# Start-up loads of the first eight adaLN weight chunks: new staging buffers, half-chunk DMAs and their completion waits

A Trainium2 kernel in raw Bass, reviewed for correctness before it was run.

## The reference

~~~python
import math
import jax, jax.numpy as jnp
from jax import lax
import numpy as np
D_MODEL = 1024
BATCH = 1
SEQ = 256
DEPTH = 2
N_MIXERS = 2
N_HEADS = 8
HEAD_DIM = D_MODEL // N_HEADS
DIFF_HALF = HEAD_DIM // 2
MOBA_BLOCK = 256
MOBA_TOPK = 3
Q_BLOCK = 128
D_FF = -(-8 * D_MODEL // (3 * 256)) * 256
N_BUCKETS = 32
MAX_EXACT = N_BUCKETS // 2
MAX_DISTANCE = 2048
N_MOBA_LAYERS = (DEPTH + 1) // 2
N_DIFF_LAYERS = DEPTH // 2
RMS_EPS = 1e-6
NEG_INF = -1e30
def rms_norm(x, g):
    x32 = x.astype(jnp.float32)
    y = x32 * lax.rsqrt(jnp.mean(x32 * x32, axis=-1, keepdims=True) + RMS_EPS)
    return (y * g.astype(jnp.float32)).astype(x.dtype)
def t5_bucket(rel):
    n = jnp.maximum(rel, 0)
    nf = jnp.maximum(n, 1).astype(jnp.float32)
    large = MAX_EXACT + (jnp.log(nf / MAX_EXACT) / math.log(MAX_DISTANCE / MAX_EXACT)
                         * (N_BUCKETS - MAX_EXACT)).astype(jnp.int32)
    large = jnp.minimum(large, N_BUCKETS - 1)
    return jnp.where(n < MAX_EXACT, n, large)
def moba_attention(h, w_qkv, w_o, rel_table):
    B, S, _ = h.shape
    pad = (-S) % MOBA_BLOCK
    s_pad = S + pad
    nb = s_pad // MOBA_BLOCK
    nq = s_pad // Q_BLOCK
    k_sel_n = min(MOBA_TOPK, nb)
    q, k, v = jnp.split(h @ w_qkv, 3, axis=-1)
    def heads(t):
        t = t.reshape(B, S, N_HEADS, HEAD_DIM).transpose(0, 2, 1, 3)
        return jnp.pad(t, ((0, 0), (0, 0), (0, pad), (0, 0)))
    q = heads(q) * (HEAD_DIM ** -0.5)
    k, v = heads(k), heads(v)
    k_blk = k.reshape(B, N_HEADS, nb, MOBA_BLOCK, HEAD_DIM)
    v_blk = v.reshape(B, N_HEADS, nb, MOBA_BLOCK, HEAD_DIM)
    k_mean = jnp.mean(k_blk, axis=3)
    q_blocks = q.reshape(B, N_HEADS, nq, Q_BLOCK, HEAD_DIM).transpose(2, 0, 1, 3, 4)
    b_idx = jnp.arange(B)[:, None, None, None]
    h_idx = jnp.arange(N_HEADS)[None, :, None, None]
    table_t = rel_table.T
    def one_block(args):
        qb, qi = args
        q_pos = qi * Q_BLOCK + jnp.arange(Q_BLOCK)
        own = qi // (MOBA_BLOCK // Q_BLOCK)
        gate = jnp.einsum('bhqd,bhnd->bhqn', qb, k_mean).astype(jnp.float32)
        gate = jnp.where(jnp.arange(nb) < own, gate, NEG_INF)
        _, sel = lax.top_k(gate, k_sel_n)
        slot_valid = jnp.repeat(jnp.arange(k_sel_n) < own, MOBA_BLOCK)
        k_sel = k_blk[b_idx, h_idx, sel].reshape(B, N_HEADS, Q_BLOCK, k_sel_n * MOBA_BLOCK, HEAD_DIM)
        v_sel = v_blk[b_idx, h_idx, sel].reshape(B, N_HEADS, Q_BLOCK, k_sel_n * MOBA_BLOCK, HEAD_DIM)
        k_pos_sel = (sel[..., None] * MOBA_BLOCK + jnp.arange(MOBA_BLOCK)).reshape(
            B, N_HEADS, Q_BLOCK, k_sel_n * MOBA_BLOCK)
        bias_sel = table_t[h_idx, t5_bucket(q_pos[None, None, :, None] - k_pos_sel)]
        s_sel = jnp.einsum('bhqd,bhqkd->bhqk', qb, k_sel).astype(jnp.float32) + bias_sel.astype(jnp.float32)
        s_sel = jnp.where(slot_valid, s_sel, NEG_INF)
        k_own = lax.dynamic_slice_in_dim(k, own * MOBA_BLOCK, MOBA_BLOCK, axis=2)
        v_own = lax.dynamic_slice_in_dim(v, own * MOBA_BLOCK, MOBA_BLOCK, axis=2)
        k_pos_own = own * MOBA_BLOCK + jnp.arange(MOBA_BLOCK)
        rel_own = q_pos[:, None] - k_pos_own[None, :]
        bias_own = jnp.moveaxis(rel_table[t5_bucket(rel_own)], -1, 0)
        s_own = jnp.einsum('bhqd,bhkd->bhqk', qb, k_own).astype(jnp.float32) + bias_own[None].astype(jnp.float32)
        s_own = jnp.where(rel_own >= 0, s_own, NEG_INF)
        p = jax.nn.softmax(jnp.concatenate([s_sel, s_own], axis=-1), axis=-1).astype(v.dtype)
        n_sel = k_sel_n * MOBA_BLOCK
        return (jnp.einsum('bhqk,bhqkd->bhqd', p[..., :n_sel], v_sel)
                + jnp.einsum('bhqk,bhkd->bhqd', p[..., n_sel:], v_own))
    o = lax.map(one_block, (q_blocks, jnp.arange(nq)))
    o = o.transpose(1, 0, 3, 2, 4).reshape(B, s_pad, D_MODEL)[:, :S]
    return o @ w_o
def diff_attention(h, w_qkv, w_o, lam, subln_g, rel_table, layer_idx):
    B, S, _ = h.shape
    nq = S // Q_BLOCK
    lambda_init = 0.8 - 0.6 * math.exp(-0.3 * layer_idx)
    q, k, v = jnp.split(h @ w_qkv, 3, axis=-1)
    q = q.reshape(B, S, N_HEADS, 2, DIFF_HALF).transpose(0, 2, 3, 1, 4) * (DIFF_HALF ** -0.5)
    k = k.reshape(B, S, N_HEADS, 2, DIFF_HALF).transpose(0, 2, 3, 1, 4)
    v = v.reshape(B, S, N_HEADS, HEAD_DIM).transpose(0, 2, 1, 3)
    lam32 = lam.astype(jnp.float32)
    lam_full = (jnp.exp(jnp.sum(lam32[0] * lam32[1])) - jnp.exp(jnp.sum(lam32[2] * lam32[3]))
                + lambda_init)
    q_blocks = q.reshape(B, N_HEADS, 2, nq, Q_BLOCK, DIFF_HALF).transpose(3, 0, 1, 2, 4, 5)
    k_pos = jnp.arange(S)
    def one_block(args):
        qb, qi = args
        q_pos = qi * Q_BLOCK + jnp.arange(Q_BLOCK)
        rel = q_pos[:, None] - k_pos[None, :]
        bias = jnp.moveaxis(rel_table[t5_bucket(rel)], -1, 0)
        s = jnp.einsum('bhcqd,bhckd->bhcqk', qb, k).astype(jnp.float32) + bias[None, :, None].astype(jnp.float32)
        s = jnp.where(rel >= 0, s, NEG_INF)
        p = jax.nn.softmax(s, axis=-1)
        a = p[:, :, 0] - lam_full * p[:, :, 1]
        return jnp.einsum('bhqk,bhkd->bhqd', a.astype(v.dtype), v)
    o = lax.map(one_block, (q_blocks, jnp.arange(nq)))
    o = o.transpose(1, 2, 0, 3, 4).reshape(B, N_HEADS, S, HEAD_DIM)
    o = rms_norm(o, subln_g) * (1.0 - lambda_init)
    o = o.transpose(0, 2, 1, 3).reshape(B, S, D_MODEL)
    return o @ w_o
def swiglu(h, w_in, w_out):
    g, u = jnp.split(h @ w_in, 2, axis=-1)
    return (jax.nn.silu(g) * u) @ w_out
def first_inputs(seed: int = 0) -> dict:
    key = jax.random.key(seed)
    ks = jax.random.split(key, 16)
    f32 = jnp.float32
    D = D_MODEL
    return {
        "x": jax.random.normal(ks[0], (BATCH, SEQ, D), f32),
        "c": jax.random.normal(ks[1], (BATCH, D), f32),
        "rel_bias": 0.5 * jax.random.normal(ks[2], (N_BUCKETS, N_HEADS), f32),
        "ada_w": jax.random.normal(ks[3], (DEPTH, D, 6 * D), f32) * D ** -0.5,
        "ada_b": 0.01 * jax.random.normal(ks[4], (DEPTH, 6 * D), f32),
        "norm_g": 1.0 + 0.1 * jax.random.normal(ks[5], (DEPTH, 4, D), f32),
        "moba_w_qkv": jax.random.normal(ks[6], (N_MOBA_LAYERS, D, 3 * D), f32) * D ** -0.5,
        "moba_w_o": jax.random.normal(ks[7], (N_MOBA_LAYERS, D, D), f32) * D ** -0.5,
        "diff_w_qkv": jax.random.normal(ks[8], (N_DIFF_LAYERS, D, 3 * D), f32) * D ** -0.5,
        "diff_w_o": jax.random.normal(ks[9], (N_DIFF_LAYERS, D, D), f32) * D ** -0.5,
        "diff_lambda": 0.1 * jax.random.normal(ks[10], (N_DIFF_LAYERS, 4, DIFF_HALF), f32),
        "diff_subln_g": 1.0 + 0.1 * jax.random.normal(ks[11], (N_DIFF_LAYERS, HEAD_DIM), f32),
        "ffn_w_in": jax.random.normal(ks[12], (DEPTH, D, 2 * D_FF), f32) * D ** -0.5,
        "ffn_w_out": jax.random.normal(ks[13], (DEPTH, D_FF, D), f32) * D_FF ** -0.5,
    }
def first_block(x, c, rel_bias, ada_w, ada_b, norm_g, moba_w_qkv, moba_w_o, diff_w_qkv, diff_w_o,
              diff_lambda, diff_subln_g, ffn_w_in, ffn_w_out):
    c_act = jax.nn.silu(c)
    for i in range(DEPTH):
        mod = (c_act @ ada_w[i] + ada_b[i])[:, None, :]
        sh_a, sc_a, g_a, sh_f, sc_f, g_f = jnp.split(mod, 6, axis=-1)
        h = rms_norm(x, norm_g[i, 0]) * (1.0 + sc_a) + sh_a
        if i % N_MIXERS == 0:
            y = moba_attention(h, moba_w_qkv[i // 2], moba_w_o[i // 2], rel_bias)
        else:
            y = diff_attention(h, diff_w_qkv[i // 2], diff_w_o[i // 2], diff_lambda[i // 2],
                               diff_subln_g[i // 2], rel_bias, i)
        x = x + g_a * rms_norm(y, norm_g[i, 1])
        h = rms_norm(x, norm_g[i, 2]) * (1.0 + sc_f) + sh_f
        x = x + g_f * rms_norm(swiglu(h, ffn_w_in[i], ffn_w_out[i]), norm_g[i, 3])
    return x
DEPTH_2 = 1
D_MIX = D_MODEL
D_POOL = D_MIX // 2
D_LRU = D_MIX - D_POOL
POOL_WINDOWS = (2, 4, 8, 16)
N_POOL_GROUPS = len(POOL_WINDOWS)
POOL_GROUP_WIDTH = D_POOL // N_POOL_GROUPS
LRU_HEADS = 8
LRU_BLOCK = D_LRU // LRU_HEADS
CONV_WIDTH = 4
LRU_C = 8.0
D_FF_2 = 4 * D_MODEL
PLE_DIM = 256
D_IN_PROJ = D_POOL + D_LRU + D_LRU
def rms_norm_2(x, g):
    xf = x.astype(jnp.float32)
    y = xf * lax.rsqrt(jnp.mean(xf * xf, axis=-1, keepdims=True) + RMS_EPS)
    return (y * g.astype(jnp.float32)).astype(x.dtype)
def multiscale_pool_mixer(u, pool_w, pool_b, pool_scale):
    B, S, _ = u.shape
    ug = u.reshape(B, S, N_POOL_GROUPS, POOL_GROUP_WIDTH).astype(jnp.float32)
    csum = jnp.cumsum(ug, axis=1)
    t = jnp.arange(S)
    outs = []
    for g, w in enumerate(POOL_WINDOWS):
        c = csum[:, :, g]
        c_lag = jnp.pad(c, ((0, 0), (w, 0), (0, 0)))[:, :S]
        count = jnp.minimum(t + 1, w).astype(jnp.float32)
        outs.append((c - c_lag) / count[None, :, None] - ug[:, :, g])
    d = jnp.stack(outs, axis=2).astype(u.dtype)
    y = jnp.einsum('bsgc,gcd->bsgd', d, pool_w) + pool_b
    return y.reshape(B, S, D_POOL) * pool_scale
def causal_depthwise_conv(u, w, b):
    S = u.shape[1]
    upad = jnp.pad(u, ((0, 0), (CONV_WIDTH - 1, 0), (0, 0)))
    y = b
    for k in range(CONV_WIDTH):
        y = y + upad[:, k:k + S] * w[k]
    return y
def _linear_recurrence_combine(c1, c2):
    a1, b1 = c1
    a2, b2 = c2
    return a1 * a2, a2 * b1 + b2
def rg_lru(u, gate_a_w, gate_a_b, gate_x_w, gate_x_b, lru_L):
    B, S, W = u.shape
    uh = u.reshape(B, S, LRU_HEADS, LRU_BLOCK)
    r = jax.nn.sigmoid(jnp.einsum('bshi,hij->bshj', uh, gate_a_w) + gate_a_b).reshape(B, S, W)
    i = jax.nn.sigmoid(jnp.einsum('bshi,hij->bshj', uh, gate_x_w) + gate_x_b).reshape(B, S, W)
    log_a = LRU_C * r.astype(jnp.float32) * jax.nn.log_sigmoid(lru_L.astype(jnp.float32))
    a = jnp.exp(log_a)
    mult = jnp.sqrt(-jnp.expm1(2.0 * log_a))
    is_first = (jnp.arange(S) == 0)[None, :, None]
    mult = jnp.where(is_first, 1.0, mult)
    b = mult * (i * u).astype(jnp.float32)
    _, h = lax.associative_scan(_linear_recurrence_combine, (a, b), axis=1)
    return h.astype(u.dtype)
def second_inputs(seed: int = 0) -> dict:
    key = jax.random.key(seed)
    ks = jax.random.split(key, 24)
    f32 = jnp.float32
    nrm = lambda k, shape, scale: jax.random.normal(k, shape, f32) * scale
    gain = lambda k, shape: 1.0 + 0.05 * jax.random.normal(k, shape, f32)
    L = DEPTH_2
    rad = jnp.sqrt(jax.random.uniform(ks[12], (L, D_LRU), f32, 0.9 ** 2, 0.999 ** 2))
    lru_L = jnp.log(rad) - jnp.log1p(-rad)
    return {
        "x": jax.random.normal(ks[0], (BATCH, SEQ, D_MODEL), f32),
        "p": jax.random.normal(ks[1], (DEPTH_2, BATCH, SEQ, PLE_DIM), f32),
        "norm_mix_g": gain(ks[2], (L, D_MODEL)),
        "w_in": nrm(ks[3], (L, D_MODEL, D_IN_PROJ), D_MODEL ** -0.5),
        "pool_w": nrm(ks[4], (L, N_POOL_GROUPS, POOL_GROUP_WIDTH, POOL_GROUP_WIDTH), POOL_GROUP_WIDTH ** -0.5),
        "pool_b": nrm(ks[5], (L, N_POOL_GROUPS, POOL_GROUP_WIDTH), 0.01),
        "pool_scale": gain(ks[6], (L, D_POOL)),
        "conv_w": nrm(ks[7], (L, CONV_WIDTH, D_LRU), CONV_WIDTH ** -0.5),
        "conv_b": nrm(ks[8], (L, D_LRU), 0.01),
        "gate_a_w": nrm(ks[9], (L, LRU_HEADS, LRU_BLOCK, LRU_BLOCK), LRU_BLOCK ** -0.5),
        "gate_a_b": nrm(ks[10], (L, LRU_HEADS, LRU_BLOCK), 0.01),
        "gate_x_w": nrm(ks[11], (L, LRU_HEADS, LRU_BLOCK, LRU_BLOCK), LRU_BLOCK ** -0.5),
        "gate_x_b": nrm(ks[13], (L, LRU_HEADS, LRU_BLOCK), 0.01),
        "lru_L": lru_L,
        "w_out": nrm(ks[14], (L, D_MIX, D_MODEL), D_MIX ** -0.5),
        "norm_mlp_g": gain(ks[15], (L, D_MODEL)),
        "w_up": nrm(ks[16], (L, D_MODEL, D_FF_2), D_MODEL ** -0.5),
        "w_down": nrm(ks[17], (L, D_FF_2, D_MODEL), D_FF_2 ** -0.5),
        "norm_ple_g": gain(ks[18], (L, D_MODEL)),
        "w_ple_gate": nrm(ks[19], (L, D_MODEL, D_MODEL), D_MODEL ** -0.5),
        "b_ple_gate": nrm(ks[20], (L, D_MODEL), 0.01),
        "w_ple_proj": nrm(ks[21], (L, PLE_DIM, D_MODEL), PLE_DIM ** -0.5),
        "norm_final_g": gain(ks[22], (D_MODEL,)),
    }
def second_block(x, p, norm_mix_g, w_in, pool_w, pool_b, pool_scale, conv_w, conv_b,
              gate_a_w, gate_a_b, gate_x_w, gate_x_b, lru_L, w_out, norm_mlp_g,
              w_up, w_down, norm_ple_g, w_ple_gate, b_ple_gate, w_ple_proj, norm_final_g):
    h = x
    for l in range(DEPTH_2):
        z = rms_norm_2(h, norm_mix_g[l])
        proj = z @ w_in[l]
        u_pool = proj[..., :D_POOL]
        u_lru = proj[..., D_POOL:D_POOL + D_LRU]
        u_gate = proj[..., D_POOL + D_LRU:]
        y_pool = multiscale_pool_mixer(u_pool, pool_w[l], pool_b[l], pool_scale[l])
        xb = causal_depthwise_conv(u_lru, conv_w[l], conv_b[l])
        y_lru = rg_lru(xb, gate_a_w[l], gate_a_b[l], gate_x_w[l], gate_x_b[l], lru_L[l])
        y_lru = y_lru * jax.nn.gelu(u_gate)
        h = h + jnp.concatenate([y_pool, y_lru], axis=-1) @ w_out[l]
        z = rms_norm_2(h, norm_mlp_g[l])
        h = h + jnp.square(jax.nn.relu(z @ w_up[l])) @ w_down[l]
        z = rms_norm_2(h, norm_ple_g[l])
        gate = jax.nn.sigmoid(z @ w_ple_gate[l] + b_ple_gate[l])
        h = h + gate * (p[l] @ w_ple_proj[l])
    return rms_norm_2(h, norm_final_g)
def setup_inputs(seed=0):
    out = dict(first_inputs(seed))
    for name, value in second_inputs(seed + 1).items():
        if name != "x":
            out[name + "_2"] = value
    return out
def reference(
    x, c, rel_bias, ada_w, ada_b, norm_g, moba_w_qkv, moba_w_o, diff_w_qkv, diff_w_o,
    diff_lambda, diff_subln_g, ffn_w_in, ffn_w_out, p_2, norm_mix_g_2, w_in_2, pool_w_2,
    pool_b_2, pool_scale_2, conv_w_2, conv_b_2, gate_a_w_2, gate_a_b_2, gate_x_w_2, gate_x_b_2,
    lru_L_2, w_out_2, norm_mlp_g_2, w_up_2, w_down_2, norm_ple_g_2, w_ple_gate_2, b_ple_gate_2,
    w_ple_proj_2, norm_final_g_2,
):
    x = first_block(
        x, c, rel_bias, ada_w, ada_b, norm_g, moba_w_qkv, moba_w_o, diff_w_qkv, diff_w_o,
        diff_lambda, diff_subln_g, ffn_w_in, ffn_w_out,
    )
    return second_block(
        x, p_2, norm_mix_g_2, w_in_2, pool_w_2, pool_b_2, pool_scale_2, conv_w_2, conv_b_2,
        gate_a_w_2, gate_a_b_2, gate_x_w_2, gate_x_b_2, lru_L_2, w_out_2, norm_mlp_g_2, w_up_2,
        w_down_2, norm_ple_g_2, w_ple_gate_2, b_ple_gate_2, w_ple_proj_2, norm_final_g_2,
    )
_drawn_inputs = setup_inputs
def setup_inputs(seed=0):
    import zlib
    import numpy as np
    out = dict(_drawn_inputs(seed))
    spreads = {}
    factors = {'pool_b_2': 8.0,
     'pool_scale_2': 3.873,
     'conv_b_2': 8.0,
     'gate_a_b_2': 64.0,
     'gate_x_b_2': 64.0,
     'norm_ple_g_2': 36.693,
     'b_ple_gate_2': 200.0}
    for name, (base, spread) in spreads.items():
        noise = np.random.default_rng([zlib.crc32(name.encode()), seed]).standard_normal(out[name].shape)
        drawn = base * np.exp(spread * noise) if base else spread * noise
        out[name] = __import__('jax').numpy.asarray(drawn.astype(out[name].dtype))
    for name, factor in factors.items():
        out[name] = (out[name] * factor).astype(out[name].dtype)
    return out
~~~

## The kernel before

This version passed the check below.

Parts that the change does not touch are left out, as marked.

~~~python
import math
from contextlib import ExitStack
import numpy as np
import concourse.bass as bass
from concourse import mybir
F32 = mybir.dt.float32
F32R = mybir.dt.float32r
BF16 = mybir.dt.bfloat16
ACT = mybir.ActivationFunctionType
ALU = mybir.AluOpType
AX_X = mybir.AxisListType.X
P = 128
D = 1024
KT = D // P
S = 256
ST = S // P
DEPTH = 2
HEADS = 8
HD = D // HEADS
HALF = HD // 2
D_FF = -(-8 * D // (3 * 256)) * 256
N_BUCKETS = 32
MAX_EXACT = N_BUCKETS // 2
MAX_DISTANCE = 2048
EPS = 1e-6
NEG_INF = -1e30
LAMBDA_INIT = 0.8 - 0.6 * math.exp(-0.3 * 1)
D_MIX_HALF = D // 2
CT = D_MIX_HALF // P
POOL_WINDOWS = (2, 4, 8, 16)
MAX_WINDOW = max(POOL_WINDOWS)
CONV = 4
LRU_C = 8.0
LRU_BLOCK = 64
D_FF_2 = 4 * D
PLE = 256
RING = 3
SLAB = 2048
PAIRS = HEADS // 2
FF_CHUNKS = D_FF // 256
UP_CHUNKS = D_FF_2 // 256
PER_LAYER = 3 * PAIRS + KT // 2 + 3 * FF_CHUNKS
ATTN = [l * PER_LAYER for l in range(DEPTH)]
OPROJ = [a + 3 * PAIRS for a in ATTN]
FFN = [o + KT // 2 for o in OPROJ]
MIX_IN = DEPTH * PER_LAYER
MIX_OUT = MIX_IN + 6
MLP = MIX_OUT + 4
PLE_PROJ = MLP + 2 * UP_CHUNKS
PLE_GATE = PLE_PROJ + 1
N_SLABS = PLE_GATE + 4
SH_A, SC_A, G_A, SH_F, SC_F, G_F = range(6)
ADA_RING = 3
FLIP_BANKS = [4, 5, 6, 7, 3, 2]
MISC = 3
FF_ACC = [4, 5, 6, 7]
PROJ_BANKS = [1, 2, 4, 5]
OP_ACC = [sorted({0, 1, 2, 4, 7} - {(a + 3 * PAIRS - 1) % RING}) for a in ATTN]
ROW_C = 6 * DEPTH * KT
R_NORM, R_MIX, R_MLP, R_PLE, R_FINAL, R_PLE_B, R_CONV_W, R_CONV_B, R_GA_B = 0, 64, 72, 80, 88, 96, 104, 120, 124
N_VECTORS = 14
N_LATE = 6
LRUC_STEPS = 17
R_GX_B, R_L, R_POOL_B, R_POOL_S, R_SUBLN = 0, 4, 8, 12, 16
class Slab:
    def __init__(self, first, stride=0, i=0):
        self.first, self.stride, self.i = first, stride, i
    def __add__(self, k):
        return Slab(self.first + k, self.stride, self.i)
    @property
    def place(self):
        return self.first % RING
    @property
    def turn(self):
        return self.first // RING + (self.stride // RING) * self.i if self.stride else self.first // RING
    def plus(self, k):
        return self.first + k + self.stride * self.i if self.stride else self.first + k
def bucket(n):
    if n < MAX_EXACT:
        return n
    f = np.float32
    large = MAX_EXACT + int(np.log(f(n) / f(MAX_EXACT)) / f(math.log(MAX_DISTANCE / MAX_EXACT))
                            * f(N_BUCKETS - MAX_EXACT))
    return min(large, N_BUCKETS - 1)
def bucket_runs():
    runs, j = [], 0
    while j < S:
# ... lines 88 to 91 left out
        j = e
    return runs
def build(nc, x, c, rel_bias, ada_w, ada_b, norm_g, moba_w_qkv, moba_w_o, diff_w_qkv, diff_w_o, diff_lambda,
          diff_subln_g, ffn_w_in, ffn_w_out, p_2, norm_mix_g_2, w_in_2, pool_w_2, pool_b_2, pool_scale_2,
          conv_w_2, conv_b_2, gate_a_w_2, gate_a_b_2, gate_x_w_2, gate_x_b_2, lru_L_2, w_out_2, norm_mlp_g_2,
          w_up_2, w_down_2, norm_ple_g_2, w_ple_gate_2, b_ple_gate_2, w_ple_proj_2, norm_final_g_2, out):
    V, A, T, G = nc.vector, nc.scalar, nc.tensor, nc.gpsimd
    ds = bass.ds
    LINE = 3 * P
    line_dram = nc.dram_tensor("bias_line", (HEADS, LINE), F32, kind="Internal").ap()
    with ExitStack() as ctx:
        def sb(name, shape, dt=F32):
            return ctx.enter_context(nc.sbuf_tensor(name, shape, dt))
        def sem(name):
            return ctx.enter_context(nc.semaphore(name))
        raw = sb("raw", [P, RING, SLAB])
        w_hi = sb("w_hi", [P, RING, SLAB], F32R)
        w_lo = sb("w_lo", [P, RING, SLAB], F32R)
        ada_raw = sb("ada_raw", [P, ADA_RING, 2, D])
        ada_sum = sb("ada_sum", [P, 3, D])
        xt = sb("xt", [P, KT, S])
        y = sb("y", [P, KT, S])
# ... lines 114 to 121 left out
        hid_lo = sb("hid_lo", [P, 2, S], F32R)
        qkv = sb("qkv", [P, 3, 2, S])
        bias = sb("bias", [P, HEADS, LINE])
        prob = sb("prob", [P, 4, LINE])
        pt = sb("pt", [P, 2, LINE])
        tabA = sb("tabA", [P, P])
# ... lines 128 to 153 left out
        inv_t = sb("inv_t", [P, MAX_WINDOW])
        lruc = sb("lruc", [P, 8, CT])
        rowsA, rowsB, rowsC = (hid[:].rearrange("p a b -> p (a b)")[:, n * P:(n + 1) * P] for n in range(3))
        def hidden_parts(chunk):
            at = slice(4 + 2 * (chunk - 1), 6 + 2 * (chunk - 1))
            return (hid_hi[:], hid_lo[:]) if chunk == 0 else (o_hi[:, at], o_lo[:, at])
        ada_hi, ada_lo = (o[:].rearrange("p a b -> p (a b)")[:, 0:D] for o in (o_hi, o_lo))
        small_w = qkv[:].rearrange("p a b c -> p (a b c)").rearrange("p (g t d) -> p g t d", g=3, t=CT)
        p_in = pt[:, :, 0:PLE]
        PADC = CONV - 1
        ul = prob[:].rearrange("p a b -> p (a b)")[:, 0:CT * (PADC + S)].rearrange("p (t s) -> p t s", t=CT)
        flat = ada_raw[:].rearrange("p a b c -> p (a b c)")
        view = lambda n: flat[:, n * CT * S:(n + 1) * CT * S].rearrange("p (t s) -> p t s", t=CT)
        xb, gate_r, gate_i, a_t, th, mult = (view(n) for n in range(6))
        bias_flat = bias[:].rearrange("p a b -> p (a b)")
        lru_h = bias_flat[:, 0:CT * S].rearrange("p (t s) -> p t s", t=CT)
        gelu_t = bias_flat[:, CT * S:2 * CT * S].rearrange("p (t s) -> p t s", t=CT)
        pool_d = bias_flat[:, 2 * CT * S:3 * CT * S].rearrange("p (t s) -> p t s", t=CT)
        PADW = MAX_WINDOW
        asum = ada_sum[:].rearrange("p a b -> p (a b)")
        win = [asum[:, n * 1280:n * 1280 + CT * (PADW + S)].rearrange("p (t s) -> p t s", t=CT) for n in range(2)]
        up = y[:].rearrange("p a b -> p (a b)")[:, 0:CT * (PADW + S)].rearrange("p (t s) -> p t s", t=CT)
        proj = bias[:].rearrange("p a b -> p (a b)")[:, 0:KT * S].rearrange("p (t s) -> p t s", t=KT)
        gate = silu_g
        out_tok = ada_raw[:, 0]
        x_tok = y[:].rearrange("p a b -> p (a b)").rearrange("p (t d) -> p t d", t=ST)
        ps = ctx.enter_context(nc.psum_tensor("ps", [P, 8, 512], F32))
        def acc(banks, t):
            return ps[:, banks[t // 2], (t % 2) * S:(t % 2) * S + S]
        slab_loaded = [sem(f"slab_loaded_{i}") for i in range(RING)]
        slab_hi, slab_lo, slab_done = sem("slab_hi"), sem("slab_lo"), sem("slab_done")
        first_mods = [sem(f"first_mods_{i}") for i in range(6)]
        ada_loaded = [sem(f"ada_loaded_{i}") for i in range(ADA_RING)]
        ada_acc, ada_reduced, mod_ready, gain_ready = (
            sem(n) for n in ("ada_acc", "ada_reduced", "mod_ready", "gain_ready"))
        c_pair_ready = sem("c_pair_ready")
        ada_hi_ready, ada_lo_ready = sem("ada_hi_ready"), sem("ada_lo_ready")
        rows_loaded, x_loaded = sem("rows_loaded"), sem("x_loaded")
        rowsA_loaded = sem("rowsA_loaded")
        ident_step, const_ready, diag_zero = sem("ident_step"), sem("const_ready"), sem("diag_zero")
        tab_turned, tab_ready, c_ready = sem("tab_turned"), sem("tab_ready"), sem("c_ready")
        rel_turned, rel_ready, line_zero, line_ready, line_stored, bias_loaded = (
            sem(n) for n in ("rel_turned", "rel_ready", "line_zero", "line_ready", "line_stored", "bias_loaded"))
        x_turned, x_ready, x_pool_ready, y_gained = (
            sem(n) for n in ("x_turned", "x_ready", "x_pool_ready", "y_gained"))
        sq_ready, sq_used, rms_ready, rstd_ready = (
            sem(n) for n in ("sq_ready", "sq_used", "rms_ready", "rstd_ready"))
# ... lines 201 to 215 left out
            sem(n) for n in ("mix_out", "conv_step", "gates_done", "gates_out", "lru_exp",
                             "lru_step", "lru_mult", "lru_scan"))
        pads_zero, pool_step, pool_done, pool_mm, pool_out, gelu_ready, lru_ready = (
            sem(n) for n in ("pads_zero", "pool_step", "pool_done", "pool_mm", "pool_out", "gelu_ready",
                             "lru_ready"))
        mix_hi, mix_ready = sem("mix_hi"), sem("mix_ready")
        p_turned, p_hi_ready, p_lo_ready = (sem(n) for n in ("p_turned", "p_hi_ready", "p_lo_ready"))
        proj_out, gate_scaled, gate_out, gate_mixed = (
            sem(n) for n in ("proj_out", "gate_scaled", "gate_out", "gate_mixed"))
        final_ready, final_turned, rms_turned, stored = (
            sem(n) for n in ("final_ready", "final_turned", "rms_turned", "stored"))
        out_act, out_dve, lru_in, inv_ready, rel_loaded, late_loaded = (
            sem(n) for n in ("out_act", "out_dve", "lru_in", "inv_ready", "rel_loaded", "late_loaded"))
        lam_loaded, bias_turned, bias_ready = sem("lam_loaded"), sem("bias_turned"), sem("bias_ready")
        def first_mod_place(m):
            if 3 <= m < 6:
                return raw[:, m - 3].rearrange("p (k n) -> p k n", k=2), first_mods[m % 6]
            return ada_raw[:, (m + 1) % ADA_RING], first_mods[m % 6]
        def wait_x(engine, update, b):
            if 1 <= update <= 4:
                if b < 2:
                    engine.wait_ge(x_pool_ready, 2 * (update - 1) + b + 1)
                else:
                    engine.wait_ge(x_ready, 2 + 2 * update + b - 1)
            else:
                engine.wait_ge(x_ready, (4 * update if update == 0 else 4 * update - 8) + b + 1)
        def cols(w, start):
            return w.rearrange("(k p) n -> p k n", p=P)[:, :, ds(start, 256)]
        def rows(w, j):
            return w.rearrange("(j k p) n -> p j k n", p=P, k=2)[:, ds(j, 1)].rearrange("p j k n -> p (j k) n")
        w_qkv = [moba_w_qkv[0], diff_w_qkv[0]]
        w_o = [moba_w_o[0], diff_w_o[0]]
        as_cols = lambda t: t.rearrange("p (k n) -> p k n", k=KT)
        as_rows = lambda t: t.rearrange("p (k n) -> p k n", k=2)
        def row_tiles(v):
            return v.rearrange("(t p) -> t p", p=P)
        block = ctx.enter_context(nc.Block())
        @block.sync
        def _(sp):
            def load(n, src, by_rows):
                if n.stride or n.first >= RING:
                    sp.wait_ge(slab_lo, n.plus(1 - RING))
                else:
                    sp.wait_ge(ada_acc, 2 * (n.first + 4))
                place = raw[:, n.place]
                sp.dma_start(as_rows(place) if by_rows else as_cols(place), src)\
                    .then_inc(slab_loaded[n.place], 16)
            sp.dma_start(rowsA[0:ROW_C, :], ada_b.rearrange("l (t p) -> (l t) p", p=P)).then_inc(rowsA_loaded, 16)
            sp.dma_start(rowsA[ROW_C:ROW_C + KT, :], row_tiles(c[0])).then_inc(rowsA_loaded, 16)
            sp.dma_start(rel_rows[:], rel_bias).then_inc(rel_loaded, 16)
            def first_mod(m):
                buffer, done = first_mod_place(m)
                if m >= 6:
                    sp.wait_ge(ada_acc, 2 * (m - 5))
                sp.dma_start(buffer, rows(ada_w[0][:, ds(m // 4 * D, D)], m % 4)).then_inc(done, 16)
            first_mod(0)
            first_mod(1)
            sp.dma_start(x_tok, x[0].rearrange("(t p) d -> p t d", p=P)).then_inc(x_loaded, 16)
            for m in range(2, 6):
                first_mod(m)
            vectors = (
                (rowsB, R_NORM, 4 * DEPTH * KT, norm_g.rearrange("l n (t p) -> (l n t) p", p=P)),
                (rowsB, R_MIX, KT, row_tiles(norm_mix_g_2[0])), (rowsB, R_MLP, KT, row_tiles(norm_mlp_g_2[0])),
                (rowsB, R_PLE, KT, row_tiles(norm_ple_g_2[0])), (rowsB, R_FINAL, KT, row_tiles(norm_final_g_2)),
                (rowsB, R_PLE_B, KT, row_tiles(b_ple_gate_2[0])),
                (rowsB, R_CONV_W, CONV * CT, conv_w_2[0].rearrange("k (t p) -> (k t) p", p=P)),
                (rowsB, R_CONV_B, CT, row_tiles(conv_b_2[0])),
                (rowsB, R_GA_B, CT, gate_a_b_2[0].rearrange("(t h) d -> t (h d)", h=2)),
                (rowsC, R_GX_B, CT, gate_x_b_2[0].rearrange("(t h) d -> t (h d)", h=2)),
                (rowsC, R_L, CT, row_tiles(lru_L_2[0])), (rowsC, R_POOL_B, CT, pool_b_2[0]),
                (rowsC, R_POOL_S, CT, row_tiles(pool_scale_2[0])), (rowsC, R_SUBLN, 1, diff_subln_g),
            )
            assert len(vectors) == N_VECTORS
            for dst, r, n, src in vectors:
                sp.dma_start(dst[r:r + n, :], src).then_inc(rows_loaded, 16)
            first_mod(6)
            first_mod(7)
            for l in range(DEPTH):
                for t in range(3):
                    load(Slab(ATTN[l] + t), cols(w_qkv[l], t * D), False)
                with sp.Fori(1, PAIRS) as j:
                    for t in range(3):
                        load(Slab(ATTN[l] + t, 3, j), cols(w_qkv[l], j * 256 + t * D), False)
                for j in range(KT // 2):
                    load(Slab(OPROJ[l] + j), rows(w_o[l], j), True)
                load(Slab(FFN[l]), cols(ffn_w_in[l], 0), False)
                load(Slab(FFN[l] + 1), cols(ffn_w_in[l], D_FF), False)
                with sp.Fori(0, FF_CHUNKS - 1) as j:
                    n = Slab(FFN[l] + 2, 3, j)
                    load(n, cols(ffn_w_in[l], j * 256 + 256), False)
                    load(n + 1, cols(ffn_w_in[l], j * 256 + (D_FF + 256)), False)
                    load(n + 2, rows(ffn_w_out[l], j), True)
                load(Slab(FFN[l] + 3 * FF_CHUNKS - 1), rows(ffn_w_out[l], FF_CHUNKS - 1), True)
                if l == 0:
                    sp.dma_start(lam_in[:], bass.AP(diff_lambda.tensor, 0, [[0, P], [HALF, 4], [1, HALF]]))\
                        .then_inc(lam_loaded, 16)
            sp.wait_ge(diag_zero, 1)
            late = [(p_in, p_2[0, 0].rearrange("(t p) d -> p t d", p=P)),
                    (small_w[:, 2], pool_w_2[0].rearrange("g c d -> c g d"))]
            for g, w in enumerate((gate_a_w_2, gate_x_w_2)):
                for hh in range(2):
                    at = slice(hh * LRU_BLOCK, (hh + 1) * LRU_BLOCK)
                    late.append((small_w[at, g, :, at], w[0].rearrange("(t h) i j -> h i t j", h=2)[hh]))
            assert len(late) == N_LATE
            for dst, src in late:
                sp.dma_start(dst, src).then_inc(late_loaded, 16)
            for s, col in enumerate((512, 768, 0, 256, 1024, 1280)):
                load(Slab(MIX_IN + s), cols(w_in_2[0], col), False)
            for j in range(KT // 2):
                load(Slab(MIX_OUT + j), rows(w_out_2[0], j), True)
            load(Slab(MLP), cols(w_up_2[0], 0), False)
            with sp.Fori(0, (UP_CHUNKS - 1) // 3) as i:
                for c3 in range(3):
                    n = Slab(MLP + 1 + 2 * c3, 6, i)
                    load(n, cols(w_up_2[0], i * 768 + 256 * (c3 + 1)), False)
                    load(n + 1, rows(w_down_2[0], i * 3 + c3), True)
            load(Slab(MLP + 2 * UP_CHUNKS - 1), rows(w_down_2[0], UP_CHUNKS - 1), True)
            load(Slab(PLE_PROJ), rows(w_ple_proj_2[0], 0), True)
            for j in range(4):
                load(Slab(PLE_GATE + j), cols(w_ple_gate_2[0], 256 * j), False)
            for t in range(ST):
                sp.wait_ge(out_act, t + 1)
                sp.wait_ge(out_dve, t + 1)
                sp.dma_start(out[0, t * P:(t + 1) * P, :], out_tok[:, t]).then_inc(stored, 16)
            sp.wait_ge(stored, 16 * ST)
        @block.gpsimd
        def _(pool):
            def load_ada(l, kp, col, place, need):
                pool.wait_ge(ada_acc, need)
                pool.dma_start(ada_raw[:, place], rows(ada_w[l][:, ds(col, D)], kp)).then_inc(ada_loaded[place], 16)
            G.memset(ident[:], 0.0).then_inc(ident_step, 1)
            pool.wait_ge(ident_step, 1)
            G.affine_select(out=ident[:], in_=ident[:], compare_op=ALU.not_equal, fill=1.0, base=0,
                            pattern=[[-1, P]], channel_multiplier=1).then_inc(ident_step, 1)
            G.memset(flip[:], 0.0).then_inc(ident_step, 1)
            pool.wait_ge(ident_step, 3)
            G.affine_select(out=flip[:], in_=flip[:], compare_op=ALU.not_equal, fill=1.0, base=1 - P,
                            pattern=[[1, P]], channel_multiplier=1).then_inc(ident_step, 1)
            G.memset(line[:], NEG_INF).then_inc(line_zero, 1)
            pool.wait_ge(line_zero, 1)
            pool.wait_ge(rel_ready, 1)
            for a, b, k in bucket_runs():
                last = G.tensor_copy(line[:, a:b], rel_t[:, k:k + 1].to_broadcast([HEADS, b - a]))
            last.then_inc(line_ready, 1)
            pool.wait_ge(line_ready, 1)
            pool.dma_start(line_dram, line[:]).then_inc(line_stored, 16)
            pool.wait_ge(line_stored, 16)
            for first, at, width in ((0, 0, S), (P, S, P)):
                src = bass.AP(line_dram.tensor, first, [[1, P], [LINE, HEADS], [1, width]])
                pool.dma_start(bias[:, :, at:at + width], src).then_inc(bias_loaded, 16)
            for t in range(MAX_WINDOW):
                last = G.memset(inv_t[:, t:t + 1], 1.0 / (t + 1))
            last.then_inc(inv_ready, 1)
            with pool.Fori(0, PAIRS) as j:
                for c3 in range(3):
                    load_ada(0, j, (G_A + c3) * D, c3, j * 6 + 2 * (8 + c3 - 2))
            def add_y_pairs(i):
                for b in range(2):
                    pair = slice(2 * b, 2 * b + 2)
                    pool.wait_ge(y_scaled, 4 * i + b + 1)
                    G.tensor_tensor(xt[:, pair], xt[:, pair], y[:, pair], ALU.add).then_inc(x_pool_ready, 1)
            for m in range(20, 24):
                load_ada(0, m % 4, G_F * D, (m + 1) % 3, 2 * (m - 2))
            add_y_pairs(0)
            with pool.Fori(0, 5) as i:
                for kp in range(4):
                    load_ada(1, kp, i * D, (kp + 1) % 2, i * 8 + 2 * (24 + kp - 1))
            add_y_pairs(1)
            with pool.Fori(0, PAIRS) as j:
                load_ada(1, j, G_F * D, 2, j * 2 + 2 * 44)
            pool.wait_ge(o_ready, DEPTH * PAIRS)
            G.memset(qkv[:], 0.0).then_inc(diag_zero, 1)
            add_y_pairs(2)
            add_y_pairs(3)
        @block.tensor
        def _(pe):
            def three(out_ap, hi_s, lo_s, hi_m, lo_m, start, stop):
                T.matmul(out_ap, hi_s, hi_m, start=start, stop=False, skip_group_check=True)
                T.matmul(out_ap, hi_s, lo_m, start=False, stop=False, skip_group_check=True)
                return T.matmul(out_ap, lo_s, hi_m, start=False, stop=stop, skip_group_check=True)
            def col_slab(n, h_base=None, norm=None):
                pe.wait_ge(slab_lo, n.plus(1))
                wh, wl = as_cols(w_hi[:, n.place]), as_cols(w_lo[:, n.place])
                for k in range(KT):
                    if h_base is not None:
                        pe.wait_ge(h_ready, h_base + k + 1)
                    for o in range(2):
                        cs = slice(o * P, o * P + P)
                        last = three(ps[:, n.place, o * S:(o + 1) * S], wh[:, k, cs], wl[:, k, cs],
                                     h_hi[:, k], h_lo[:, k], k == 0 and o == 0, k == KT - 1)
                    if k == KT - 1:
                        last.then_inc(slab_done, 1)
                    if norm is not None and k in (3, 5, 7):
                        sum_pair(norm, (k - 3) // 2, y)
                if norm is not None:
                    sum_pair(norm, 3, y)
            def v_slab(n):
                pe.wait_ge(slab_lo, n.plus(1))
                wh, wl = as_cols(w_hi[:, n.place]), as_cols(w_lo[:, n.place])
                for k in range(KT):
                    for t in range(ST):
                        ts = slice(t * P, t * P + P)
                        last = three(ps[:, n.place, t * 256:(t + 1) * 256], h_hi[:, k, ts], h_lo[:, k, ts],
                                     wh[:, k], wl[:, k], k == 0 and t == 0, k == KT - 1)
                last.then_inc(slab_done, 1)
            def row_slab(n, banks, hi, lo, first, final, norm=None, meanwhile=None):
                pe.wait_ge(slab_lo, n.plus(1))
                wh, wl = as_rows(w_hi[:, n.place]), as_rows(w_lo[:, n.place])
                for t in range(KT):
                    cs = slice(t * P, t * P + P)
# ... lines 426 to 430 left out
                    if final and t % 2 == 1 and t < KT - 1:
                        last.then_inc(acc_done, 1)
                        if norm is not None and t > 1:
                            sum_pair(norm, t // 2 - 1)
                last.then_inc(slab_done, 1)
                if norm is not None:
                    sum_pair(norm, 2)
                    sum_pair(norm, 3)
            def sum_pair(norm, b, squares=None):
                pe.wait_ge(sq_ready, 4 * norm + b + 1)
                for o in range(2):
                    tile = sq[:, b % 2, o] if squares is None else squares[:, 2 * b + o]
                    last = T.matmul(ps[:, MISC, 0:S], ones[:], tile, start=b == 0 and o == 0,
                                    stop=b == 3 and o == 1, skip_group_check=True)
# ... lines 445 to 448 left out
            def reduce_mods(bank, slots, first=0):
                for s in range(first, slots):
                    for t in range(KT):
                        last = T.matmul(ps[:, bank, s * KT + t:s * KT + t + 1], ada_sum[:, s, t * P:(t + 1) * P],
                                        ones[:, 0:1], start=True, stop=True)
                last.then_inc(ada_reduced, 1)
# ... lines 455 to 482 left out
            pe.wait_ge(rel_ready, 1)
            pe.wait_ge(ada_acc, 2 * 4)
            reduce_mods(1, 1)
            pe.wait_ge(tab_ready, 3)
            pe.wait_ge(ada_acc, 2 * 8)
            reduce_mods(0, 2, 1)
            pe.wait_ge(ident_step, 4)
# ... lines 490 to 497 left out
            for l in range(DEPTH):
# ... lines 499 to 558 left out
                for j in range(KT // 2):
                    if j == 2:
                        turn_probs(pairs, (5, 6))
                        attend(pairs)
                        if l == 0:
                            pe.wait_ge(ada_acc, 2 * 20)
                            reduce_mods(5, 3)
                        else:
                            pe.wait_ge(ada_acc, 2 * 48)
                            reduce_mods(5, 1)
                            head_squares(PAIRS)
# ... lines 570 to 589 left out
                if l == 0:
                    pe.wait_ge(ada_acc, 2 * 24)
                    reduce_mods(MISC, 1)
                with pe.Fori(0, (FF_CHUNKS - 1) // 2) as i:
# ... lines 594 to 685 left out
        def _(act):
            def split_hi(n):
                if n.first >= N_SLABS:
                    return
                act.wait_ge(slab_loaded[n.place], n.turn * 16 + 16)
                if n.stride or n.first >= RING:
                    act.wait_ge(slab_done, n.plus(1 - RING))
                A.activation(w_hi[:, n.place], raw[:, n.place], ACT.Copy).then_inc(slab_hi, 1)
            def norm(k, src, wait, after=None):
                A.preload_act_table(ACT.Sqrt)
# ... lines 696 to 760 left out
            for l in range(DEPTH):
# ... lines 762 to 789 left out
                def pair(j, n, first):
# ... lines 791 to 796 left out
                    act.wait_ge(slab_done, n.plus(2))
                    A.activation(qkv[:, 1], ps[:, (n + 1).place], ACT.Copy).then_inc(qkv_out, 1)
                    if l == 0 and first:
                        bias_out(range(3, 6))
# ... lines 801 to 807 left out
                    act.wait_ge(slab_done, n.plus(3))
                    A.activation(qkv[:, 2], ps[:, (n + 2).place], ACT.Copy).then_inc(qkv_out, 1)
                    if l and not first:
                        heads_hi(j, ds(2 * j - 2, 2))
# ... lines 812 to 828 left out
                def gated(n):
                    act.wait_ge(slab_done, n.plus(1))
                    A.activation(silu_g[:], ps[:, n.place], ACT.Silu).then_inc(silu_ready, 1)
                def hidden_hi(chunk, parts):
                    act.wait_ge(hid_ready, chunk)
# ... lines 834 to 840 left out
                with act.Fori(0, (FF_CHUNKS - 1) // 2) as i:
                    for c2 in range(2):
# ... lines 843 to 846 left out
                        if l == 0 and c2 == 1:
                            act.wait_ge(ada_acc, i * 8 + 2 * 28)
                            act.wait_ge(ada_reduced, i + 4)
                            A.activation(ada_hi, ada_sum[:, 0], ACT.Copy).then_inc(ada_hi_ready, 1)
                        split_hi(n + 4)
                        hidden_hi(i * 2 + (FF_CHUNKS * l + c2 + 2), 1 - c2)
# ... lines 853 to 863 left out
            for s in range(3, 7):
                split_hi(n + s)
            for g, dst in enumerate((gate_r, gate_i)):
                act.wait_ge(gates_done, g + 1)
                for t in range(CT):
# ... lines 869 to 912 left out
            def projection_out():
                for b, bank in enumerate(PROJ_BANKS):
                    if b < 3:
                        act.wait_ge(acc_done, 3 * 6 + b + 1)
# ... lines 917 to 939 left out
            act.wait_ge(sq_used, 4 * 12)
            A.activation(rms[:], ps[:, MISC, 0:S], ACT.Sqrt, bias=eps[:, 0:1], scale=1.0 / D).then_inc(rms_ready, 1)
            act.wait_ge(final_turned, 4)
            act.wait_ge(rstd_ready, 12)
            for t in range(ST):
                A.activation(out_tok[:, t, 0:512], ps[:, 4 + 2 * t], ACT.Copy, scale=rstd_tok[:, t:t + 1])\
                    .then_inc(out_act, 1)
        @block.vector
        def _(dve):
            def split_lo(n):
                if n.first >= N_SLABS:
                    return
                dve.wait_ge(slab_hi, n.plus(1))
                V.tensor_tensor(w_lo[:, n.place], raw[:, n.place], w_hi[:, n.place].bitcast(F32),
                                ALU.subtract).then_inc(slab_lo, 1)
            def ada(m, place, count, slot, scalars, fresh, buffer=None, loaded=None):
                buffer = ada_raw[:, place] if buffer is None else buffer
                dve.wait_ge(loaded or ada_loaded[place], count)
                for k in range(2):
                    if fresh and k == 0:
                        V.tensor_scalar(ada_sum[:, slot], buffer[:, k], scalars[k], None, ALU.mult)\
                            .then_inc(ada_acc, 1)
                    else:
                        dve.wait_ge(ada_acc, m * 2 + k)
                        V.scalar_tensor_tensor(out=ada_sum[:, slot], in0=buffer[:, k], scalar=scalars[k],
                                               in1=ada_sum[:, slot], op0=ALU.mult, op1=ALU.add)\
                            .then_inc(ada_acc, 1)
            def c_cols(kp):
                return [c_act[:, 2 * kp + k:2 * kp + k + 1] for k in range(2)]
            def ada_static(m, slot):
                place = (m + 1) % ADA_RING
                if m < 8:
                    buffer, loaded = first_mod_place(m)
                    ada(m, place, 32 if m >= 6 else 16, slot, c_cols(m % 4), m % 4 == 0, buffer, loaded)
                else:
                    ada(m, place, 16 * ((m + 1) // 3 - 2), slot, c_cols(m % 4), m % 4 == 0)
            def mod(g, bank, s):
                V.tensor_tensor(mods[:, g], ps[:, bank, s * KT:(s + 1) * KT], tabA[:, g * KT:(g + 1) * KT], ALU.add)\
                    .then_inc(mod_ready, 1)
            def gain_of(i):
                l, k = i // 4, i % 4
                g = 6 * l + (SC_A, G_A, SC_F, G_F)[k]
                dve.wait_ge(mod_ready, g + 1)
                V.scalar_tensor_tensor(out=gain[:, i], in0=mods[:, g], scalar=1.0 if k % 2 == 0 else 0.0,
                                       in1=tabB[:, R_NORM + i * KT:R_NORM + (i + 1) * KT], op0=ALU.add,
                                       op1=ALU.mult).then_inc(gain_ready, 1)
            def inverse_rms(k):
                dve.wait_ge(rms_ready, k + 1)
                V.reciprocal(rstd[:], rms[:]).then_inc(rstd_ready, 1)
                dve.wait_ge(rstd_ready, k + 1)
            def h_input(k, i, gains, shift, inverted=False):
                if not inverted:
                    inverse_rms(k)
                def low(t):
                    dve.wait_ge(h_hi_ready, 8 * i + t + 1)
                    if shift is None:
                        V.tensor_tensor(h_lo[:, t], y[:, t], h_hi[:, t].bitcast(F32), ALU.subtract)\
                            .then_inc(h_ready, 1)
# ... lines 998 to 1013 left out
            def bank(n):
                return ps[:, n.place].rearrange("p (o s) -> p o s", o=2)
            def bank_done(b, sums, slab):
                if b < 3:
# ... lines 1018 to 1066 left out
            for l in range(DEPTH):
                units = 1 + l
                def biased(pairs, h0):
                    dve.wait_ge(s_done, pairs)
                    if l == 0:
                        V.tensor_tensor(prob[:, 0:2, 0:S], ps[:, 4].rearrange("p (h s) -> p h s", h=2),
                                        bias[:, ds(h0, 2), 0:S], ALU.add)
                        last = V.tensor_tensor(prob[:, 0:2, S:S + P], ps[:, 5, 0:S].rearrange("p (h s) -> p h s", h=2),
                                               bias[:, ds(h0, 2), S:S + P], ALU.add)
                    else:
                        for hh in range(2):
                            for cc in range(2):
                                V.tensor_tensor(prob[:, 2 * hh + cc:2 * hh + cc + 1, 0:S],
                                                ps[:, 4 + cc:5 + cc, hh * S:(hh + 1) * S],
                                                bias[:, ds(h0 + hh, 1), 0:S], ALU.add)
                                u, b = 2 * hh + cc, 6 + cc
                                last = V.tensor_tensor(prob[:, u:u + 1, S:S + P], ps[:, b:b + 1, hh * P:(hh + 1) * P],
                                                       bias[:, ds(h0 + hh, 1), S:S + P], ALU.add)
                    last.then_inc(s_biased, 1)
                    dve.wait_ge(s_biased, pairs)
                    U = 2 * units
                    V.tensor_reduce(sums[:, 0, 0:U], prob[:, 0:U, 0:S], AX_X, ALU.max)
                    V.tensor_reduce(sums[:, 1, 0:U], prob[:, 0:U, S:S + P], AX_X, ALU.max).then_inc(s_max, 1)
                    dve.wait_ge(s_max, pairs)
                    V.tensor_scalar(maxes[:, :, 0:U], sums[:, :, 0:U], -1.0, None, ALU.mult).then_inc(s_negmax, 1)
                def normalised(pairs, j):
                    U = 2 * units
# ... lines 1094 to 1134 left out
                def pair(j, n, first):
                    pairs = j + PAIRS * l
                    split_lo(n + 2)
                    V.tensor_copy(c_pair[:], c_act[:, ds(2 * j, 2)]).then_inc(c_pair_ready, 1)
                    dve.wait_ge(c_pair_ready, pairs + 1)
                    cs = [c_pair[:, k:k + 1] for k in range(2)]
# ... lines 1141 to 1251 left out
                if l == 0:
# ... lines 1253 to 1260 left out
                    def step(ins):
                        done[0] += 1
                        ins.then_inc(lruc_step, 1)
                        dve.wait_ge(lruc_step, done[0])
                    u, s1, s2, q = lruc[:, 2], lruc[:, 3], lruc[:, 4], lruc[:, 5]
                    step(V.tensor_scalar(s1, u, 2.0, None, ALU.add))
# ... lines 1267 to 1420 left out
_INS = ['x', 'c', 'rel_bias', 'ada_w', 'ada_b', 'norm_g', 'moba_w_qkv', 'moba_w_o', 'diff_w_qkv', 'diff_w_o',
# ... lines 1422 to 1425 left out
def kernel(**inputs):
# ... lines 1427 to 1430 left out
    for name in _INS:
        a = np.ascontiguousarray(inputs[name])
        arrays[f"in_{name}"] = a
        args.append(nc.dram_tensor(f"in_{name}", a.shape, mybir.dt.from_np(a.dtype), kind="ExternalInput").ap())
    args.append(nc.dram_tensor("out_x", (1, S, D), F32, kind="ExternalOutput").ap())
# ... lines 1436 to 1438 left out
~~~

## The change

The first eight chunks of `ada_w` are all fetched at the start, without waiting for a ring slot to come free. Chunks 0 and 1 borrow `bias`, `qkv` and `prob`, which are idle at that point, chunks 2 to 4 borrow the three `raw` slabs, and chunks 5 to 7 take the `ada_raw` ring. Each chunk arrives as two DMAs of one [128, 1024] half each, so VectorE can start multiplying the first half while the second is still on its way. The waits of the first slab loads and of the bias load are adjusted to the new owners of those buffers.

~~~diff
--- before.py
+++ after.py
@@ -165,8 +165,10 @@
         flat = ada_raw[:].rearrange("p a b c -> p (a b c)")
         view = lambda n: flat[:, n * CT * S:(n + 1) * CT * S].rearrange("p (t s) -> p t s", t=CT)
         xb, gate_r, gate_i, a_t, th, mult = (view(n) for n in range(6))
         bias_flat = bias[:].rearrange("p a b -> p (a b)")
+        flat_qkv = qkv[:].rearrange("p a b c -> p (a b c)")
+        flat_prob = prob[:].rearrange("p a b -> p (a b)")
         lru_h = bias_flat[:, 0:CT * S].rearrange("p (t s) -> p t s", t=CT)
         gelu_t = bias_flat[:, CT * S:2 * CT * S].rearrange("p (t s) -> p t s", t=CT)
         pool_d = bias_flat[:, 2 * CT * S:3 * CT * S].rearrange("p (t s) -> p t s", t=CT)
         PADW = MAX_WINDOW
@@ -181,9 +183,9 @@
         def acc(banks, t):
             return ps[:, banks[t // 2], (t % 2) * S:(t % 2) * S + S]
         slab_loaded = [sem(f"slab_loaded_{i}") for i in range(RING)]
         slab_hi, slab_lo, slab_done = sem("slab_hi"), sem("slab_lo"), sem("slab_done")
-        first_mods = [sem(f"first_mods_{i}") for i in range(6)]
+        first_mods = [sem(f"first_mods_{i}") for i in range(8)]
         ada_loaded = [sem(f"ada_loaded_{i}") for i in range(ADA_RING)]
         ada_acc, ada_reduced, mod_ready, gain_ready = (
             sem(n) for n in ("ada_acc", "ada_reduced", "mod_ready", "gain_ready"))
         c_pair_ready = sem("c_pair_ready")
@@ -227,11 +229,16 @@
         out_act, out_dve, lru_in, inv_ready, rel_loaded, late_loaded = (
             sem(n) for n in ("out_act", "out_dve", "lru_in", "inv_ready", "rel_loaded", "late_loaded"))
         lam_loaded, bias_turned, bias_ready = sem("lam_loaded"), sem("bias_turned"), sem("bias_ready")
         def first_mod_place(m):
-            if 3 <= m < 6:
-                return raw[:, m - 3].rearrange("p (k n) -> p k n", k=2), first_mods[m % 6]
-            return ada_raw[:, (m + 1) % ADA_RING], first_mods[m % 6]
+            if m == 0:
+                return bias_flat[:, 0:D], bias_flat[:, D:2 * D]
+            if m == 1:
+                return flat_qkv[:, 0:D], flat_prob[:, 0:D]
+            if m < 5:
+                return raw[:, 4 - m, 0:D], raw[:, 4 - m, D:2 * D]
+            place = (m + 1) % ADA_RING
+            return ada_raw[:, place, 0], ada_raw[:, place, 1]
         def wait_x(engine, update, b):
             if 1 <= update <= 4:
                 if b < 2:
                     engine.wait_ge(x_pool_ready, 2 * (update - 1) + b + 1)
@@ -255,24 +262,23 @@
             def load(n, src, by_rows):
                 if n.stride or n.first >= RING:
                     sp.wait_ge(slab_lo, n.plus(1 - RING))
                 else:
-                    sp.wait_ge(ada_acc, 2 * (n.first + 4))
+                    sp.wait_ge(ada_acc, 2 * (5 - n.first))
                 place = raw[:, n.place]
                 sp.dma_start(as_rows(place) if by_rows else as_cols(place), src)\
                     .then_inc(slab_loaded[n.place], 16)
             sp.dma_start(rowsA[0:ROW_C, :], ada_b.rearrange("l (t p) -> (l t) p", p=P)).then_inc(rowsA_loaded, 16)
             sp.dma_start(rowsA[ROW_C:ROW_C + KT, :], row_tiles(c[0])).then_inc(rowsA_loaded, 16)
             sp.dma_start(rel_rows[:], rel_bias).then_inc(rel_loaded, 16)
             def first_mod(m):
-                buffer, done = first_mod_place(m)
-                if m >= 6:
-                    sp.wait_ge(ada_acc, 2 * (m - 5))
-                sp.dma_start(buffer, rows(ada_w[0][:, ds(m // 4 * D, D)], m % 4)).then_inc(done, 16)
+                part = rows(ada_w[0][:, ds(m // 4 * D, D)], m % 4)
+                for k, buffer in enumerate(first_mod_place(m)):
+                    sp.dma_start(buffer, part[:, k]).then_inc(first_mods[m], 16)
             first_mod(0)
             first_mod(1)
             sp.dma_start(x_tok, x[0].rearrange("(t p) d -> p t d", p=P)).then_inc(x_loaded, 16)
-            for m in range(2, 6):
+            for m in range(2, 8):
                 first_mod(m)
             vectors = (
                 (rowsB, R_NORM, 4 * DEPTH * KT, norm_g.rearrange("l n (t p) -> (l n t) p", p=P)),
                 (rowsB, R_MIX, KT, row_tiles(norm_mix_g_2[0])), (rowsB, R_MLP, KT, row_tiles(norm_mlp_g_2[0])),
@@ -287,10 +293,8 @@
             )
             assert len(vectors) == N_VECTORS
             for dst, r, n, src in vectors:
                 sp.dma_start(dst[r:r + n, :], src).then_inc(rows_loaded, 16)
-            first_mod(6)
-            first_mod(7)
             for l in range(DEPTH):
                 for t in range(3):
                     load(Slab(ATTN[l] + t), cols(w_qkv[l], t * D), False)
                 with sp.Fori(1, PAIRS) as j:
@@ -360,8 +364,9 @@
             pool.wait_ge(line_ready, 1)
             pool.dma_start(line_dram, line[:]).then_inc(line_stored, 16)
             pool.wait_ge(line_stored, 16)
             for first, at, width in ((0, 0, S), (P, S, P)):
+                pool.wait_ge(ada_acc, 2)
                 src = bass.AP(line_dram.tensor, first, [[1, P], [LINE, HEADS], [1, width]])
                 pool.dma_start(bias[:, :, at:at + width], src).then_inc(bias_loaded, 16)
             for t in range(MAX_WINDOW):
                 last = G.memset(inv_t[:, t:t + 1], 1.0 / (t + 1))
@@ -951,27 +956,29 @@
                     return
                 dve.wait_ge(slab_hi, n.plus(1))
                 V.tensor_tensor(w_lo[:, n.place], raw[:, n.place], w_hi[:, n.place].bitcast(F32),
                                 ALU.subtract).then_inc(slab_lo, 1)
-            def ada(m, place, count, slot, scalars, fresh, buffer=None, loaded=None):
-                buffer = ada_raw[:, place] if buffer is None else buffer
-                dve.wait_ge(loaded or ada_loaded[place], count)
+            def ada(m, place, count, slot, scalars, fresh, first_halves=None):
+                halves = first_halves or (ada_raw[:, place, 0], ada_raw[:, place, 1])
                 for k in range(2):
+                    if first_halves:
+                        dve.wait_ge(first_mods[m], 16 * (k + 1))
+                    elif k == 0:
+                        dve.wait_ge(ada_loaded[place], count)
                     if fresh and k == 0:
-                        V.tensor_scalar(ada_sum[:, slot], buffer[:, k], scalars[k], None, ALU.mult)\
+                        V.tensor_scalar(ada_sum[:, slot], halves[k], scalars[k], None, ALU.mult)\
                             .then_inc(ada_acc, 1)
                     else:
                         dve.wait_ge(ada_acc, m * 2 + k)
-                        V.scalar_tensor_tensor(out=ada_sum[:, slot], in0=buffer[:, k], scalar=scalars[k],
+                        V.scalar_tensor_tensor(out=ada_sum[:, slot], in0=halves[k], scalar=scalars[k],
                                                in1=ada_sum[:, slot], op0=ALU.mult, op1=ALU.add)\
                             .then_inc(ada_acc, 1)
             def c_cols(kp):
                 return [c_act[:, 2 * kp + k:2 * kp + k + 1] for k in range(2)]
             def ada_static(m, slot):
                 place = (m + 1) % ADA_RING
                 if m < 8:
-                    buffer, loaded = first_mod_place(m)
-                    ada(m, place, 32 if m >= 6 else 16, slot, c_cols(m % 4), m % 4 == 0, buffer, loaded)
+                    ada(m, place, 0, slot, c_cols(m % 4), m % 4 == 0, first_mod_place(m))
                 else:
                     ada(m, place, 16 * ((m + 1) // 3 - 2), slot, c_cols(m % 4), m % 4 == 0)
             def mod(g, bank, s):
                 V.tensor_tensor(mods[:, g], ps[:, bank, s * KT:(s + 1) * KT], tabA[:, g * KT:(g + 1) * KT], ALU.add)\
~~~

## The check

The check is the build for the chip, then a run in the instruction-level simulator with its race detector on. The run must end, and the outputs must be finite and agree with the reference within bounds. The ways it can end:

A. it passes
B. a data race: two accesses to the same memory (SBUF, PSUM or DRAM) that nothing orders, a PSUM bank conflict among them
C. a semaphore race: a wait that different increments can meet, or an increment or clear that is not ordered with a wait and can change what the wait sees
D. deadlock or hang: instructions wait on each other for ever, whether the build finds the cycle, the simulator stops, or the run times out
E. NaN or inf turns up in an output or on the way
F. wrong values: finite, but they differ from the reference by more than the check allows
G. a read of memory that was never written or still holds another tile's data, or an access out of bounds
H. the build refuses the kernel: no space, an operand or instruction that the hardware rules do not allow, or a check of the builder such as low-precision accumulation
I. the chip stops the program with an error

## The review, before the run

**Completion semaphore of the half chunks (least trusted).** `first_mod(m)` issues two DMAs back to back, with no wait between them, and both end in `.then_inc(first_mods[m], 16)`. VectorE then runs `dve.wait_ge(first_mods[m], 16 * (k + 1))`.

For k = 1 the threshold is 32, the full total, so both halves have landed. For k = 0 the threshold is 16 while up to 32 increments are in flight from two DMAs.

The Trainium skill's page "DMA: Bandwidth & Descriptors" says that a DMA's 16 counts come from engines that finish independently. It adds that when two in-flight DMAs share a semaphore, the second can fill the first one's count. With 128 partitions each half uses all 16 engines. Nine counts from half 0 plus seven from half 1 make 16 while seven engines still owe their partitions of half 0.

Nothing else shown orders `V.tensor_scalar(ada_sum[:, slot], halves[k], ...)` (m = 0, 4), or the k = 0 `scalar_tensor_tensor` of the other chunks, after half 0. Issuing both from SP does not order their completions.

The version before used one DMA per count. When it reused `first_mods[0]` and `first_mods[1]` for chunks 6 and 7, it first waited on `ada_acc`. `slab_loaded` and `ada_loaded` are kept per slot for the same reason. The new pattern breaks that discipline in all eight chunks. A detector that asks which increments can meet a wait should object at the first such wait, even if the simulated timing delivers the data.

**Buffers lent to chunks 0 and 1.**
- `bias` holds 8·384 = 3072 floats per partition and 2048 are used. The pool now waits `ada_acc >= 2` before loading the bias, which is after both halves of chunk 0 are read. Safe.
- `qkv` and `prob` hold 1536 floats each and 1024 are used. The first visible `qkv` copies follow `slab_done`, which follows `slab_lo`, `slab_hi`, `slab_loaded` and SP's wait for `ada_acc >= 10`. Chunk 1 is finished at 4. `prob` is written by VectorE after the scores. Safe on the visible lines.

**`raw` slabs.** Chunks 2, 3 and 4 sit in slabs 2, 1 and 0. `2 * (5 - n.first)` gives 10, 8 and 6 for slabs 0, 1 and 2, exactly the counts after chunks 4, 3 and 2. Safe.

**`ada_raw` ring.** Chunks 5, 6 and 7 take places 0, 1 and 2, each once. The pool's first reuse waits `2 * (8 + c3 - 2)` = 12, 14, 16, the counts after chunks 5, 6 and 7. `ada_loaded` is still counted only by the pool, so 16 for chunk 8 stays right.

**Deadlock.** SP no longer waits in `first_mod`. Slab 0 now needs 10 instead of 8, which would hang only if VectorE demanded slab 0 before chunk 4. The set-up order is partly hidden, but the first `h_input` needs chunks 0 to 7 anyway. The pool's new wait needs only chunk 0, whose inputs do not depend on the bias load.

**Shapes and build.** `part[:, k]` is [128, 1024], and so is every destination half. All are F32. `ada_raw[:, place, k]` is the former `buffer[:, k]`. Every half is written whole before use if its DMA is awaited. Two more semaphores are unlikely to exceed the 256 on the core, of which some are reserved.

**Numerics.** The order of the multiply-accumulate and its scalars is unchanged.

The remaining doubt is whether the detector takes DMAs of one queue as completing in order. The existing per-slot semaphores suggest that it does not.

Chances: A 14%, B 7%, C 72%, D 2%, E 1%, F 1%, G 1%, H 1%, I 1%.

Forecast: C

## The result

The version failed with a semaphore race.

~~~text
SemaphoreRace: DVE (I-5188) waits for semaphore $106 first_mods_0 >= 16, which can be met by SP (I-55) (incremented it to 16) and also by SP (I-56) (incremented it to 32): on hardware the wait may pass after either.
~~~

## The repair

A later version passed the same check. Against the failing version:

~~~diff
--- before.py
+++ after.py
@@ -953,23 +953,23 @@
         def _(dve):
             def split_lo(n):
                 if n.first >= N_SLABS:
                     return
                 dve.wait_ge(slab_hi, n.plus(1))
                 V.tensor_tensor(w_lo[:, n.place], raw[:, n.place], w_hi[:, n.place].bitcast(F32),
                                 ALU.subtract).then_inc(slab_lo, 1)
             def ada(m, place, count, slot, scalars, fresh, first_halves=None):
                 halves = first_halves or (ada_raw[:, place, 0], ada_raw[:, place, 1])
+                if first_halves:
+                    dve.wait_ge(first_mods[m], 32)
+                else:
+                    dve.wait_ge(ada_loaded[place], count)
                 for k in range(2):
-                    if first_halves:
-                        dve.wait_ge(first_mods[m], 16 * (k + 1))
-                    elif k == 0:
-                        dve.wait_ge(ada_loaded[place], count)
                     if fresh and k == 0:
                         V.tensor_scalar(ada_sum[:, slot], halves[k], scalars[k], None, ALU.mult)\
                             .then_inc(ada_acc, 1)
                     else:
                         dve.wait_ge(ada_acc, m * 2 + k)
                         V.scalar_tensor_tensor(out=ada_sum[:, slot], in0=halves[k], scalar=scalars[k],
                                                in1=ada_sum[:, slot], op0=ALU.mult, op1=ALU.add)\
                             .then_inc(ada_acc, 1)
             def c_cols(kp):
~~~

## Why

The fault lies in two places that must agree. In `first_mod(m)` the loop `for k, buffer in enumerate(first_mod_place(m))` issues two DMAs, and each ends in `.then_inc(first_mods[m], 16)`. No wait stands between them, so both can be in flight on one semaphore. In `ada`, VectorE then waits `dve.wait_ge(first_mods[m], 16 * (k + 1))`, which is 16 for the first half and 32 for the second.

The second threshold is sound. In this version each entry of `first_mods` serves one chunk, so its total is 2 · 16 = 32, and 32 is reached only when both halves have landed.

The first threshold is not sound. Sixteen is half of what the two DMAs will deliver, and the code needs it to mean that half 0 has landed. The counts carry no label saying which DMA they came from. Half 1 can supply some of the sixteen while part of half 0 is missing.

No other line shown orders the first multiply after half 0. Both DMAs being issued from SP, in order, fixes the order of issue and not of completion.

The tool's message says just this for chunk 0. The only increments of `first_mods_0` are the two DMAs of `first_mod(0)`. The message names two SP instructions, I-55 and I-56, which bring the count to 16 and to 32, and says that the wait for 16 may pass after either. Chunks 1 to 7 run the same code with their own semaphores. The message printed names only `first_mods_0`.

The earlier version also put two DMAs on one semaphore in places: chunks 0 and 6 shared `first_mods[0]`, and chunks 1 and 7 shared `first_mods[1]`. It was clean because SP waited `sp.wait_ge(ada_acc, 2 * (m - 5))` before issuing chunk 6 or 7. For chunk 6 that is 2, the count after both halves of chunk 0 had been consumed. The wait for 16 was therefore over before the second DMA started.

The repair hoists the wait out of the `k` loop and makes it `dve.wait_ge(first_mods[m], 32)`. This is a cure, not a silencing. VectorE now reads either half only after every count of both DMAs has arrived, and no partial mix can reach 32.

The `else` branch with `ada_loaded[place]` behaves as it did before. That wait already ran once, at `k == 0`, and is only written in a new place.

The repair touches nothing else. The borrowed buffers, the pool's `ada_acc >= 2` wait and the slab waits `2 * (5 - n.first)` were thus in the version that passed.

The price is that VectorE no longer starts on the first half while the second is in flight. Giving each half its own semaphore, sixteen in all with a wait for 16 on each, should keep that overlap (not run).

The evidence does not settle whether the simulated run would have computed wrong values, since the race report is the only result shown.

## On a chip

Yes, this can do harm on a chip: the wait can pass while some partitions of half 0 still hold old bytes, so `ada_sum` and the modulation derived from it can come out wrong. The Trainium skill's page "DMA: Bandwidth & Descriptors" reports this on trn2, where two in-flight DMAs on one semaphore left 1 to 8 partitions stale and a separate semaphore per buffer removed it. How often this kernel would be hit is not shown.

## The review in hindsight

The review forecast C and named the lines the message points at. The step that decided it was setting the threshold against the total: "For k = 0 the threshold is 16 while up to 32 increments are in flight from two DMAs." It then looked for another order between the two DMAs and found none.

It also compared this with the older sharing of `first_mods[0]`, where a wait on `ada_acc` came before the reuse. That comparison explains why two DMAs on one semaphore passed before and failed now.

Its last doubt was whether the detector treats DMAs of one queue as completing in order. The message closes that: both DMAs come from SP, and either is said to meet the wait.

The checks of borrowed buffers, slab thresholds and the `ada_raw` ring agree with the repaired version, which left those lines alone and passed.

## What to carry to other kernels

When one DMA is split into several on the same semaphore, list, for each wait, every increment that may have landed or be in flight by then, and compare the sum with the wait. With nothing to hold back the later transfer until the earlier one has landed, a wait for less than that sum does not say which transfer has landed, even if one engine issued them in order. Wait for the full total, give each transfer its own semaphore, or hold back the second transfer until the first wait is over.
